# A change to a kernel

A Trainium2 kernel in Tile for eight cores. Each change is traced through the code before it is run; then its result is given, and at the end why.

## The inputs

From the reference program:

~~~python
D_MODEL = 1024
BATCH = 1
SEQ = 128
DEPTH = 2
DEC_BATCH = 1
DEC_SEQ = 128
PAST_LEN = 128
GRID_W = 64
N_MIXERS = 2
N_CONV_LAYERS = (DEPTH + 1) // 2
N_ATTN_LAYERS = DEPTH // 2
CONV_WIDTH = 31
CONV_PAD = CONV_WIDTH // 2
N_HEADS = 16
N_KV_HEADS = 4
HEAD_DIM = 64
GQA_GROUP = N_HEADS // N_KV_HEADS
ATTN_WIDTH = N_HEADS * HEAD_DIM
WINDOW = 128
BAND_BLOCK = WINDOW
ROPE_THETA = 10000.0
ROPE_PAIRS = HEAD_DIM // 4
N_EXPERTS = 64
N_EXPERT_GROUPS = 8
TOPK_GROUPS = 4
TOP_K = 8
D_EXPERT = 256
D_SHARED = 256
ROUTED_SCALE = 2.5
MOE_BLOCK = 128
NORM_EPS = 1e-6
N_ADA = 6
kernel_name = 'hybrid_conv_swa_moe_diffusion_step'
~~~

The reference program's inputs, by name, type and shape, before any split over the cores:

~~~text
x_prompt: bfloat16 [1, 128, 1024]
x_sample: bfloat16 [1, 128, 1024]
cache_k: bfloat16 [1, 1, 128, 4, 64]
cache_v: bfloat16 [1, 1, 128, 4, 64]
c: bfloat16 [1, 1024]
c_ctx: bfloat16 [1024]
ada_w: bfloat16 [2, 1024, 6144]
ada_b: bfloat16 [2, 6144]
norm_mix: bfloat16 [2, 1024]
norm_ffn: bfloat16 [2, 1024]
conv_w1: bfloat16 [1, 1024, 2048]
conv_b1: bfloat16 [1, 2048]
conv_dw: bfloat16 [1, 31, 1024]
conv_dw_b: bfloat16 [1, 1024]
conv_norm: bfloat16 [1, 1024]
conv_w2: bfloat16 [1, 1024, 1024]
conv_b2: bfloat16 [1, 1024]
attn_wqkv: bfloat16 [1, 1024, 1536]
attn_q_norm: bfloat16 [1, 64]
attn_k_norm: bfloat16 [1, 64]
attn_sink: bfloat16 [1, 16]
attn_wo: bfloat16 [1, 1024, 1024]
router_w: bfloat16 [2, 1024, 64]
router_bias: bfloat16 [2, 64]
exp_w_gate: bfloat16 [2, 64, 1024, 256]
exp_w_up: bfloat16 [2, 64, 1024, 256]
exp_w_down: bfloat16 [2, 64, 256, 1024]
sh_w_gate: bfloat16 [2, 1024, 256]
sh_w_up: bfloat16 [2, 1024, 256]
sh_w_down: bfloat16 [2, 256, 1024]
~~~

## The kernel

This version passes the check below.

~~~python
import numpy as np
import concourse.bass as bass
from concourse import mybir
from concourse.kernels.custom_comms.mesh import tile_mesh_allgather_device, tile_mesh_alltoall_device
BF = mybir.dt.bfloat16
F32 = mybir.dt.float32
ACT = mybir.ActivationFunctionType
ALU = mybir.AluOpType
AX = mybir.AxisListType
M8 = ("core_a", "core_b", "hbm")
G = [list(range(8))]
EPS = 1e-6
NE = 8
NPE = 21
WINDOW = 1.95
def input_shard_spec():
    return {
        "ada_w": (None, None, M8),
        "ada_b": (None, M8),
        "conv_dw": (None, None, M8),
        "conv_dw_b": (None, M8),
        "cache_k": (None, None, None, ("core_a", "core_b"), None),
        "cache_v": (None, None, None, ("core_a", "core_b"), None),
        "attn_sink": (None, M8),
        "exp_w_gate": (None, M8, None, None),
        "exp_w_up": (None, M8, None, None),
        "exp_w_down": (None, M8, None, None),
        "sh_w_gate": (None, None, M8),
        "sh_w_up": (None, None, M8),
        "sh_w_down": (None, M8, None),
    }
def _rope_tables():
    inv = 10000.0 ** (-np.arange(16, dtype=np.float32) / np.float32(16))
    t = np.arange(128)
    row, col = (t // 64).astype(np.float32), (t % 64).astype(np.float32)
    out = np.zeros((128, 2, 64), np.float32)
    for i, pos in enumerate((row, col)):
        ang = pos[:, None] * inv[None, :].astype(np.float32)
        c, s = np.cos(ang), np.sin(ang)
        o = 32 * i
        out[:, 0, o:o + 16] = c
        out[:, 0, o + 16:o + 32] = c
        out[:, 1, o:o + 16] = -s
        out[:, 1, o + 16:o + 32] = s
    return out.reshape(128, 128)
class Clock:
    def __init__(self):
        self.free, self.ready, self.by = dict.fromkeys("VAPT", 0.0), {}, {}
        self.defer, self.pending = False, 0
    def start(self, t):
        self.free = dict.fromkeys("VAPT", t)
        self.ready = {k: min(v, t) if self.by.get(k) else v for k, v in self.ready.items()}
    def exchange(self, out, in_, dur):
        self.ready[out.name] = self.ready.get(in_.name, 0.0) + dur
        self.by[out.name] = "X"
class Op:
    def __init__(self, clock, eng, what, f, args, kw):
        self.c, self.eng, self.f, self.args, self.kw = clock, eng, f, args, kw
        aps = [a for a in list(args) + list(kw.values()) if hasattr(a, "free_size")]
        out = self.out = kw.get("out", aps[0])
        self.reads = [a.name for a in aps if a is not out] + ([out.name] if what == "matmul" and not kw.get("start") else [])
        n = 1
        for d in out.shape[1:]:
            n *= d
        psum = any("PS" in str(a.space) for a in aps)
        if eng == "T":
            self.dur = max(0.03, 1.23 * n / 2400.0)
            if aps[1].dtype == F32 and what == "matmul":
                self.dur = 4 * max(0.05, self.dur)
        elif eng == "V":
            self.dur = 0.07 + n / 960.0 * (0.5 if what == "tensor_copy" and not psum else 1.0)
        elif eng == "A":
            self.dur = (0.05 if psum else 0.093) + n / 1200.0
        else:
            self.dur = 0.12 + n / 500.0 + (0.35 if ALU.pow in args else 0.0)
        self.after = 0.0
        clock.pending += 1
    def start(self):
        c = self.c
        t = max(c.free[self.eng], self.after)
        for a in self.reads:
            by = c.by.get(a)
            t = max(t, c.ready.get(a, 0.0) + (0.0 if by == self.eng == "T" else 0.13 if by == self.eng else 0.2))
        return t
    def __call__(self):
        c = self.c
        t = self.start() + self.dur
        c.free[self.eng] = c.ready[self.out.name] = t
        c.by[self.out.name] = self.eng
        if self.kw.get("accum_out") is not None:
            c.ready[self.kw["accum_out"].name] = t
        c.pending -= 1
        return self.f(*self.args, **self.kw)
class Timed:
    def __init__(self, clock, eng, name):
        self._c, self._e, self._n = clock, eng, name
    def __getattr__(self, what):
        f = getattr(self._e, what)
        if what in ("dma_start", "memset", "affine_select"):
            return f
        def call(*args, **kw):
            op = Op(self._c, self._n, what, f, args, kw)
            return op if self._c.defer else op()
        return call
class Loader:
    def __init__(self, tc, clock):
        self.tc, self.clock, self.sent, self.t = tc, clock, [], 16.0
    def __call__(self, out, in_, us=0.42):
        d = self.tc.nc.sync.dma_start(out=out, in_=in_)
        ahead, i = 0.0, len(self.sent) - 1
        while i >= 0 and ahead < WINDOW:
            ahead += self.sent[i][1]
            i -= 1
        if ahead >= WINDOW and i >= 0:
            self.tc.add_manual_dep(
                d.ins, self.sent[i][0].ins.name,
                mybir.DependencyInfo(mybir.DependencyClass.Sync, mybir.DependencyReason.DATA),
                reason="load depth")
        self.sent.append((d, us))
        self.t += 1.14 * us
        self.clock.ready[out.name] = self.t + 2.0
        return d
def kernel(tc, ins, outs):
    nc = tc.nc
    E = mybir.EngineType
    with (
        tc.sbuf_pool(name="const", bufs=1) as cp,
        tc.sbuf_pool(name="wk", bufs=1) as wk,
        tc.sbuf_pool(name="b2x", bufs=3) as b2x,
        tc.sbuf_pool(name="b2y", bufs=3) as b2y,
        tc.sbuf_pool(name="f4x", bufs=3) as f4x,
        tc.sbuf_pool(name="f4y", bufs=3) as f4y,
        tc.sbuf_pool(name="ew", bufs=8) as ewp,
        tc.sbuf_pool(name="sgp", bufs=4) as sgp,
        tc.sbuf_pool(name="hp", bufs=3) as hp,
        tc.psum_pool(name="accp", bufs=1) as accp,
        tc.psum_pool(name="bankx", bufs=2) as bankx,
        tc.psum_pool(name="banky", bufs=2) as banky,
        tc.psum_pool(name="bankm", bufs=2) as bankm,
        tc.manual_schedule(engines={E.PE, E.DVE, E.Activation}),
    ):
        pid = nc.sync.partition_id()
        pidv = nc.vector.partition_id()
        pidp = nc.gpsimd.partition_id()
        clock = Clock()
        load = Loader(tc, clock)
        V, A_, P_, T = (Timed(clock, e, n) for e, n in
                        ((nc.vector, "V"), (nc.scalar, "A"), (nc.gpsimd, "P"), (nc.tensor, "T")))
        at = [0]
        def bank(shape=(128, 512), dt=F32):
            return (bankx, banky, bankm)[at[0]].tile(list(shape), dt, name="bk")
        def f4():
            return (f4x, f4y)[at[0]].tile([128, 8, 129], F32, name="f4")
        def b2():
            return (b2x, b2y)[at[0]].tile([128, 8, 128], BF, name="b2")
        turns = [0, 0, 0]
        def turn(s):
            turns[s] ^= 1
            return f"x{s}{turns[s]}"
        def gather(s, out, in_):
            tile_mesh_allgather_device(tc, out, in_, "R p f -> S p R f", replica_groups=G, stream=turn(s))
            clock.exchange(out, in_, 3.0)
        def kp(a):
            return a.rearrange("(k p) f -> p k f", p=128)
        def ew():
            return ewp.tile([128, 3, 2048], BF, name="ew")
        early = ew()[:].rearrange("p a b -> p (a b)")
        xt = early[:, 0:2048].rearrange("p (s f) -> p s f", s=2)
        dg = early[:, 2048:2048 + 31 * 128].rearrange("p (j f) -> p j f", j=31)
        r8 = lambda a: a.rearrange("(r c) -> r c", c=128)
        va = wk.tile([28, 128], BF, name="va")
        vb_ = wk.tile([75, 128], BF, name="vbb")
        A_.dma_start(out=va[0:8], in_=r8(ins["c_ctx"][:]))
        A_.dma_start(out=va[8:16], in_=r8(ins["c"][0]))
        A_.dma_start(out=va[16:28], in_=ins["ada_b"].rearrange("l (r c) -> (l r) c", c=128))
        aw = [ew()[:].rearrange("p a b -> p (a b)").rearrange("p (k f) -> p k f", k=8) for l in range(2)]
        awv = [kp(ins["ada_w"][l]) for l in range(2)]
        sy = nc.sync
        for q in range(4):
            sy.dma_start(out=aw[0][:, 2 * q:2 * q + 2], in_=awv[0][:, 2 * q:2 * q + 2])
        sy.dma_start(out=xt[:, 0], in_=ins["x_prompt"][0])
        sy.dma_start(out=xt[:, 1], in_=ins["x_sample"][0])
        P_.dma_start(out=vb_[43:59], in_=ins["norm_mix"].rearrange("l (r c) -> (l r) c", c=128))
        b1 = ins["conv_b1"][0].rearrange("(h r c) -> h r c", h=2, c=128)
        w1 = wk.tile([128, 8, 2, 128], BF, name="w1")
        w1v = ins["conv_w1"][0].rearrange("(k p) (h c) -> p k h c", p=128, h=2)
        for h in range(2):
            for q in range(2):
                k4 = slice(4 * q, 4 * q + 4)
                load(w1[:, k4, 1 - h], w1v[:, k4, 1 - h, bass.ds(pid * 128, 128)], 0.73)
        P_.dma_start(out=vb_[0:31], in_=ins["conv_dw"][0])
        P_.dma_start(out=vb_[59:75], in_=ins["norm_ffn"].rearrange("l (r c) -> (l r) c", c=128))
        P_.dma_start(out=vb_[32:40], in_=r8(ins["conv_norm"][0]))
        sy.dma_start(out=vb_[31:32], in_=ins["conv_dw_b"][:, :])
        sy.dma_start(out=vb_[40:41], in_=r8(ins["conv_b2"][0])[bass.ds(pid, 1)])
        sy.dma_start(out=vb_[41:42], in_=b1[0, bass.ds(pid, 1)])
        sy.dma_start(out=vb_[42:43], in_=b1[1, bass.ds(pid, 1)])
        w2 = wk.tile([128, 8, 128], BF, name="w2")
        for q in range(2):
            k4 = slice(4 * q, 4 * q + 4)
            load(w2[:, k4], kp(ins["conv_w2"][0])[:, k4, bass.ds(pid * 128, 128)], 0.73)
        rw = [wk.tile([128, 8, 64], BF, name=f"rw{l}") for l in range(2)]
        shg = [wk.tile([128, 8, 64], BF, name=f"shg{l}") for l in range(2)]
        shd = [wk.tile([64, 1024], BF, name=f"shd{l}") for l in range(2)]
        def load_small(l):
            load(rw[l][:], kp(ins["router_w"][l]), 0.73)
            load(shg[l][:, :, 0:32], kp(ins["sh_w_gate"][l]))
            load(shg[l][:, :, 32:64], kp(ins["sh_w_up"][l]))
            load(shd[l][32:64], ins["sh_w_down"][l])
        load_small(0)
        rb = wk.tile([128, 2, 64], BF, name="rb")
        load(rb[:], ins["router_bias"][:, :].partition_broadcast(128))
        for q in range(8):
            load(aw[1][:, q:q + 1], awv[1][:, q:q + 1], 0.6)
        def load_expert(l, e):
            w = ew()
            load.t = max(load.t, clock.free["T"])
            for i, nm in enumerate(("exp_w_gate", "exp_w_up")):
                d = w[:, i].rearrange("p (k f) -> p k f", k=8)
                v = kp(ins[nm][l, e])
                for q in range(4):
                    load(d[:, 2 * q:2 * q + 2], v[:, 2 * q:2 * q + 2])
            d = w[:, 2].rearrange("p (k f) -> p k f", k=2)
            v = kp(ins["exp_w_down"][l, e])
            for q in range(2):
                for h in range(2):
                    load(d[:, q, 512 * h:512 * h + 512], v[:, q, 512 * h:512 * h + 512])
            return w
        side = {}
        experts = [[load_expert(0, e) for e in range(NE)], []]
        load_small(1)
        wq = wk.tile([128, 8, 256], BF, name="wq")
        wqv = kp(ins["attn_wqkv"][0])
        for q in range(2):
            k4 = slice(4 * q, 4 * q + 4)
            load(wq[:, k4, 0:128], wqv[:, k4, bass.ds(pid * 128, 128)], 0.73)
        kvh = pid // 2
        load(wq[:, :, 128:192], wqv[:, :, bass.ds(kvh * 64 + 1024, 64)], 0.73)
        load(wq[:, :, 192:256], wqv[:, :, bass.ds(kvh * 64 + 1280, 64)], 0.73)
        wo = wk.tile([128, 8, 128], BF, name="wo")
        for q in range(2):
            k4 = slice(4 * q, 4 * q + 4)
            load(wo[:, k4], kp(ins["attn_wo"][0])[:, k4, bass.ds(pid * 128, 128)], 0.73)
        kc = wk.tile([128, 2, 64], BF, name="kc")
        vc = wk.tile([128, 64], BF, name="vc")
        for i in range(2):
            load(kc[:, i], ins["cache_k"][0, 0, :, 0])
        load(vc[:], ins["cache_v"][0, 0, :, 0])
        nw = wk.tile([128, 3, 64], BF, name="nw")
        load(nw[:, 0], ins["attn_q_norm"][0].partition_broadcast(128))
        load(nw[:, 1], ins["attn_q_norm"][0].partition_broadcast(128))
        load(nw[:, 2], ins["attn_k_norm"][0].partition_broadcast(128))
        snk = wk.tile([128, 2], BF, name="snk")
        load(snk[:], ins["attn_sink"][0].partition_broadcast(128))
        rope_d = nc.inline_tensor(_rope_tables(), name="rope_tab")
        rope = wk.tile([128, 2, 64], F32, name="rope")
        load(rope[:].rearrange("p a b -> p (a b)"), rope_d[:, :])
        ident_f = cp.tile([128, 128], F32, name="ident_f")
        P_.memset(ident_f[:], 0.0)
        P_.affine_select(out=ident_f[:], in_=ident_f[:], compare_op=ALU.not_equal, fill=1.0, base=0,
                         pattern=[[-1, 128]], channel_multiplier=1)
        ident = cp.tile([128, 128], BF, name="ident")
        V.tensor_copy(ident[:], ident_f[:])
        pick = cp.tile([4, 2], F32, name="pick")
        V.tensor_tensor(pick[:], ident_f[0:4, 0:2], ident_f[0:4, 2:4], ALU.add)
        one = cp.tile([128, 1], BF, name="one")
        V.memset(one[:], 1.0)
        mhalf = cp.tile([128, 1], F32, name="mhalf")
        V.memset(mhalf[:], -0.5)
        upad = [wk.tile([128, 2, 158], BF, name=f"upad{s}") for s in range(2)]
        uf = [wk.tile([128, 158], F32, name=f"uf{s}") for s in range(2)]
        for s in range(2):
            V.memset(upad[s][:], 0.0)
            V.memset(uf[s][:], 0.0)
        vp = bank((128, 28), BF)
        T.transpose(vp[:], va[:], ident[0:28, 0:28])
        vec = cp.tile([128, 28], F32, name="vec")
        V.tensor_copy(vec[:], vp[:])
        sc32 = cp.tile([128, 16], F32, name="sc32")
        A_.activation(sc32[:], vec[:, 0:16], ACT.Silu)
        sc = cp.tile([128, 2, 16], BF, name="sc")
        V.tensor_copy(sc[:, 0], sc32[:])
        V.tensor_tensor(sc[:, 1], sc32[:], sc[:, 0], ALU.subtract)
        scv = sc[:].rearrange("p x (s k) -> p k x s", s=2)
        vec2 = cp.tile([128, 75], F32, name="vec2")
        def ada_own(l):
            ps = bank((128, 6, 4))
            for k in range(8):
                for j in range(6):
                    yield T.matmul(ps[:, j].rearrange("p (x s) -> p x s", x=2), aw[l][:, k, 128 * j:128 * j + 128], scv[:, k],
                             start=(k == 0 and j == 0), stop=(k == 7), skip_group_check=True)
            own = wk.tile([128, 6, 2], F32, name=f"adao{l}")
            yield V.tensor_tensor(own[:], ps[:, :, 0:2],
                            vec[:, 16 + 6 * l:22 + 6 * l].unsqueeze(2).to_broadcast([128, 6, 2]), ALU.add)
            yield V.tensor_tensor(own[:], own[:], ps[:, :, 2:4], ALU.add)
            al = cp.tile([128, 8, 12], F32, name=f"ada{l}")
            gather(2, al[:], own[:].rearrange("p j s -> p (j s)"))
            return al
        def ada_use(l, al):
            av = al[:].rearrange("p r (j s) -> p (r j) s", s=2)
            A = []
            sh = []
            for n, (shift, scale, gcol) in enumerate(((0, 1, 43 + 8 * l), (3, 4, 59 + 8 * l))):
                a = cp.tile([128, 8, 2], F32, name=f"A{l}{n}")
                yield V.scalar_tensor_tensor(a[:], av[:, 8 * scale:8 * scale + 8], 1.0,
                                       vec2[:, gcol:gcol + 8].unsqueeze(2).to_broadcast([128, 8, 2]), ALU.add, ALU.mult)
                A.append(a)
                st = cp.tile([128, 8, 4], BF, name=f"sh{l}{n}")
                sh.append(st)
            mine = cp.tile([128, 6, 1, 2], F32, name=f"mine{l}")
            def rest():
                for n, shift in enumerate((0, 3)):
                    s_ = av[:, 8 * shift:8 * shift + 8]
                    yield V.tensor_copy(sh[n][:, :, 0:2], s_)
                    yield V.tensor_tensor(sh[n][:, :, 2:4], s_, sh[n][:, :, 0:2], ALU.subtract)
                yield V.tensor_copy(mine[:], av.rearrange("p (i r) s -> p i r s", r=8)[:, :, bass.ds(pidv, 1)])
            return (av, mine[:, :, 0], A, sh), rest
        def now(gen):
            try:
                while True:
                    next(gen)
            except StopIteration as stop:
                return stop.value
        def rstd_r(s, ssum):
            r = wk.tile([128, 1], F32, name=f"rstd{s}")
            yield V.tensor_scalar(r[:], ssum, 1.0 / 1024.0, EPS, ALU.mult, ALU.add)
            yield P_.tensor_tensor(r[:], r[:], mhalf[:], ALU.pow)
            return r
        def gathered_r(s, full):
            ssum = wk.tile([128, 1], F32, name=f"ssum{s}")
            yield V.tensor_reduce(ssum[:], full[:, :, 128], AX.X, ALU.add)
            return (yield from rstd_r(s, ssum[:]))
        def r_bcast(s, r):
            ps = bank((128, 128))
            yield T.matmul(ps[:], r[:].to_broadcast([128, 128]), ident_f[:], start=True, stop=True)
            rs = wk.tile([128, 128], F32, name=f"rs{s}")
            yield A_.copy(rs[:], ps[:])
            return rs
        def exchange(s, own):
            sq = wk.tile([128, 128], BF, name=f"sqo{s}")
            yield A_.square(sq[:], own[:, 0:128])
            ps = bank((128, 1))
            yield T.matmul(ps[:], sq[:], one[:], start=True, stop=True)
            yield V.tensor_copy(own[:, 128:129], ps[:])
            full = f4()
            gather(s, full[:], own[:])
            return full
        def scale_split(s, full, A):
            ya, hi, lo = f4(), b2(), b2()
            for q in range(4):
                sl = slice(2 * q, 2 * q + 2)
                yield V.tensor_tensor(ya[:, sl, 0:128], full[:, sl, 0:128], A[:, sl, s:s + 1].to_broadcast([128, 2, 128]), ALU.mult)
                yield A_.copy(hi[:, sl], ya[:, sl, 0:128])
                if q < 2:
                    yield P_.tensor_tensor(lo[:, sl], ya[:, sl, 0:128], hi[:, sl], ALU.subtract)
            for q in range(2, 4):
                sl = slice(2 * q, 2 * q + 2)
                yield V.tensor_tensor(lo[:, sl], ya[:, sl, 0:128], hi[:, sl], ALU.subtract)
            return hi, lo
        def bcast_shift(sh, w, n, name):
            ps = bank((4, n))
            for d in range(8):
                yield T.matmul(ps[:], sh[:, d], w[:, d], start=(d == 0), stop=(d == 7))
            row = wk.tile([4, n], F32, name="row" + name)
            yield V.tensor_copy(row[:], ps[:])
            ps2 = bank((128, 2, n))
            for s in range(2):
                yield T.matmul(ps2[:, s], pick[:, s:s + 1].to_broadcast([4, 128]), row[:], start=True, stop=True)
            out = cp.tile([128, 2, n], F32, name=name)
            yield V.tensor_copy(out[:], ps2[:])
            return out
        rwf = wk.tile([128, 8, 64], F32, name="rwf")
        def moe_pre(l, s, ada, full, shrw, box):
            av, mine, A, sh = ada
            def t(shape, name):
                return wk.tile(list(shape), F32, name=f"{name}{s}")
            r = yield from gathered_r(s, full)
            ya = f4()
            for q in range(4):
                sl = slice(2 * q, 2 * q + 2)
                yield V.tensor_tensor(ya[:, sl, 0:128], full[:, sl, 0:128], A[1][:, sl, s:s + 1].to_broadcast([128, 2, 128]), ALU.mult)
            rs = yield from r_bcast(s, r)
            lg = bank((128, 64))
            for d in range(8):
                yield T.matmul(lg[:], ya[:, d, 0:128], rwf[:, d], start=(d == 0), stop=(d == 7))
            th = t((128, 64), "th")
            yield V.scalar_tensor_tensor(th[:], lg[:], r[:], shrw[:, s], ALU.mult, ALU.add)
            yield A_.activation(th[:], th[:], ACT.Tanh, scale=0.5)
            h = wk.tile([128, 8, 128], BF, name=f"h{s}")
            def hpart(qs):
                for q in qs:
                    sl = slice(2 * q, 2 * q + 2)
                    yield V.tensor_mul(full[:, sl, 0:128], full[:, sl, 0:128], rs[:].unsqueeze(1).to_broadcast([128, 2, 128]))
                    for d in range(2 * q, 2 * q + 2):
                        yield A_.activation(h[:, d], full[:, d, 0:128], ACT.Identity, bias=av[:, 24 + d, s:s + 1], scale=A[1][:, d, s:s + 1])
            yield from hpart((0,))
            scr = t((128, 64), "scr")
            yield V.tensor_scalar(scr[:], th[:], 0.5, 0.5, ALU.mult, ALU.add)
            ch = t((128, 64), "ch")
            yield V.tensor_tensor(ch[:], scr[:], rb[:, l], ALU.add)
            yield from hpart((1,))
            m8 = t((128, 8, 8), "m8")
            chg = ch[:].rearrange("p (g e) -> p g e", e=8)
            for q in range(8):
                yield V.max(m8[:, q], chg[:, q])
            yield from hpart((2,))
            gs = t((128, 8), "gs")
            yield V.tensor_tensor(gs[:], m8[:, :, 0], m8[:, :, 1], ALU.add)
            yield from hpart((3,))
            box["h"] = h
            g8 = t((128, 8), "g8")
            yield V.max(g8[:], gs[:])
            gm = t((128, 8), "gm")
            yield V.tensor_scalar(gm[:], gs[:], g8[:, 3:4], -1e30, ALU.is_lt, ALU.mult)
            yield V.tensor_tensor(chg, chg, gm[:].unsqueeze(2).to_broadcast([128, 8, 8]), ALU.add)
            t8 = t((128, 8), "t8")
            W = t((128, 64), "W")
            den = t((128, 1), "den")
            yield V.max(t8[:], ch[:])
            yield V.scalar_tensor_tensor(W[:], ch[:], t8[:, 7:8], scr[:], ALU.is_ge, ALU.mult, accum_out=den[:])
            rd = t((128, 1), "rd")
            yield V.reciprocal(rd[:], den[:])
            wo_ = t((128, 8), "wown")
            yield V.tensor_scalar(wo_[:], W[:, bass.ds(pidv * 8, 8)], rd[:], 1.25, ALU.mult, ALU.mult)
            whl = wk.tile([128, 2, 8], BF, name=f"whl{s}")
            yield V.tensor_copy(whl[:, 0], wo_[:])
            yield V.tensor_tensor(whl[:, 1], wo_[:], whl[:, 0], ALU.subtract)
            wb = wk.tile([128, 8, 128], F32, name=f"wb{s}")
            for e4 in range(0, 8, 4):
                bp = bank((128, 4, 128))
                for e in range(e4, e4 + 4):
                    for x in range(2):
                        yield T.matmul(bp[:, e - e4], whl[:, x, e:e + 1].to_broadcast([128, 128]), ident[:], start=(x == 0), stop=(x == 1))
                yield A_.copy(wb[:, e4:e4 + 4], bp[:])
            box["wb"] = wb
        def moe_matmuls(l, s, box, accs):
            while "h" not in box:
                yield
            h = box["h"]
            sp = bank((64, 128))
            for d in range(8):
                yield T.matmul(sp[:], shg[l][:, d], h[:, d], start=(d == 0), stop=(d == 7))
            box["sp"] = sp
            gus, hh = box["gu"], box["hh"]
            def half(e, gu, i):
                ww = experts[l][e][:, i].rearrange("p (k f) -> p k f", k=8)
                for f in range(2):
                    for k in range(8):
                        yield T.matmul(gu[:, 2 * i + f], ww[:, k, 128 * f:128 * f + 128], h[:, k], start=(k == 0), stop=(k == 7))
            def down(e):
                wd = experts[l][e][:, 2].rearrange("p (k f) -> p k f", k=2)
                if e == 0:
                    while side.get("posted", 0) < 2 * l + s:
                        yield
                    accs.extend(accp.tile([128, 4, 128], F32, name=f"acc{i}") for i in range(2))
                    for d in range(8):
                        yield T.matmul(accs[d // 4][:, d % 4], shd[l][32:64, 128 * d:128 * d + 128], box["sh"][32:64],
                                       start=(d % 4 == 0), stop=False, skip_group_check=True)
                for d in range(8):
                    for f in range(2):
                        yield T.matmul(accs[d // 4][:, d % 4], wd[:, f, 128 * d:128 * d + 128], hh[e][:, f], start=False,
                                       stop=(e == NE - 1 and f == 1), skip_group_check=True)
                if (l, s) == (0, 1):
                    experts[1].append(load_expert(1, e))
            n = e = 0
            while e < NE:
                if e < len(hh) and (e + 2 <= n or n == NE):
                    yield from down(e)
                    e += 1
                    box["down"] = e
                elif n < NE and n < 2 + box.get("gated", 0):
                    gu = bank((128, 4, 128))
                    yield from half(n, gu, 0)
                    yield from half(n, gu, 1)
                    gus.append(gu)
                    n += 1
                else:
                    yield
            box["done"] = True
        def moe_middle(l, s, box):
            while "sp" not in box:
                yield
            sp = box["sp"]
            sh_s = wk.tile([64, 2, 128], F32, name="sh_s")
            yield A_.activation(sh_s[32:64, 0], sp[0:32], ACT.Tanh, scale=0.5)
            yield A_.mul(sh_s[32:64, 1], sp[0:32], 0.5)
            sh_h = wk.tile([64, 128], BF, name="sh_h")
            yield V.scalar_tensor_tensor(sh_s[32:64, 0], sh_s[32:64, 0], 1.0, sh_s[32:64, 1], ALU.add, ALU.mult)
            yield V.tensor_tensor(sh_h[32:64], sp[32:64], sh_s[32:64, 0], ALU.mult)
            box["sh"] = sh_h
            glu, e = [], 0
            while e < NE:
                n = len(glu)
                if n < NE and n < e + 4 and n < len(box["gu"]):
                    gu = box["gu"][n]
                    sg = sgp.tile([128, 2, 128], F32, name="sg")
                    yield A_.activation(sg[:], gu[:, 0:2], ACT.Tanh, scale=0.5)
                    yield V.scalar_tensor_tensor(sg[:], sg[:], 1.0, gu[:, 0:2], ALU.add, ALU.mult)
                    yield V.tensor_tensor(sg[:], sg[:], gu[:, 2:4], ALU.mult)
                    glu.append(sg)
                    box["gated"] = n + 1
                elif e < n and "wb" in box and e < 3 + box.get("down", 0):
                    hh = hp.tile([128, 2, 128], BF, name="hh")
                    yield V.tensor_tensor(hh[:], glu[e][:], box["wb"][:, e:e + 1].to_broadcast([128, 2, 128]), ALU.mult)
                    box["hh"].append(hh)
                    e += 1
                else:
                    yield
        def moe_post(s, acc, mine, own):
            pt = b2()
            yield V.tensor_copy(pt[:, 0:4], acc[0][:])
            yield A_.copy(pt[:, 4:8], acc[1][:])
            side["posted"] = side.get("posted", 0) + 1
            rx = b2()
            tile_mesh_alltoall_device(tc, rx[:], pt[:], replica_groups=G, stream=turn(s))
            clock.exchange(rx[:], pt[:], 2.8)
            rp = bank((128, 128))
            for q in range(8):
                yield T.matmul(rp[:], ident[:], rx[:, q], start=(q == 0), stop=(q == 7))
            yield V.scalar_tensor_tensor(own[:, 0:128], rp[:], mine[:, 5, s:s + 1], own[:, 0:128], ALU.mult, ALU.add)
        al0 = now(ada_own(0))
        own = [cp.tile([128, 129], F32, name=f"own{s}") for s in range(2)]
        y0, rr0 = [], []
        for s in range(2):
            at[0] = s
            xsq = b2()
            xss = wk.tile([128, 1], F32, name=f"xss{s}")
            A_.activation(xsq[:].rearrange("p a b -> p (a b)"), xt[:, s], ACT.Square, accum_out=xss[:])
            y = f4()
            xp = bank((128, 8, 128), BF)
            for d in range(8):
                T.transpose(xp[:, d], xt[:, s, 128 * d:128 * d + 128], ident[:])
            V.tensor_copy(y[:, 0:4, 0:128], xp[:, 0:4])
            A_.copy(y[:, 4:8, 0:128], xp[:, 4:8])
            rr0.append(xss)
            y0.append(y)
        vp2 = bank((128, 75), BF)
        T.transpose(vp2[:], vb_[:], ident[0:75, 0:75])
        V.tensor_copy(vec2[:], vp2[:])
        ada0, rest0 = now(ada_use(0, al0))
        av0, mine0, A0, sh0 = ada0
        cb = wk.tile([128, 2, 2], F32, name="cb")
        def mix_residual(s, mine, mp):
            yield V.scalar_tensor_tensor(own[s][:, 0:128], mp[:], mine[:, 2, s:s + 1], own[s][:, 0:128], ALU.mult, ALU.add)
        gb = [wk.tile([128, 1], F32, name=f"gb{s}") for s in range(2)]
        def conv_layer(s):
            hi, lo = yield from scale_split(s, y0[s], A0[0])
            r0 = yield from rstd_r(s, rr0[s][:])
            yield P_.tensor_copy(own[s][:, 0:128].unsqueeze(1), y0[s][:, bass.ds(pidp, 1), 0:128])
            up_ = bank((128, 2, 128))
            def part(src_, x, half, ks):
                for k in ks:
                    yield T.matmul(up_[:, half], w1[:, k, half], src_[:, k], start=(x == 0 and k == 0 and half == 1),
                             stop=(x == 1 and k == 7), skip_group_check=True)
            yield from part(hi, 0, 1, range(8))
            yield from part(hi, 0, 0, range(8))
            yield from part(lo, 1, 1, range(8))
            yield from part(lo, 1, 0, range(8))
            if s == 0:
                yield from rest0()
                bp = bank((128, 2, 4))
                for half in range(2):
                    for k in range(8):
                        yield T.matmul(bp[:, half], w1[:, k, half], sh0[0][:, k],
                                 start=(k == 0), stop=(k == 7))
                yield V.tensor_tensor(cb[:], bp[:, :, 0:2], vec2[:, 41:43].unsqueeze(2).to_broadcast([128, 2, 2]), ALU.add)
                yield V.tensor_tensor(cb[:], cb[:], bp[:, :, 2:4], ALU.add)
                yield V.tensor_scalar(cb[:], cb[:], 0.5, None, ALU.mult)
            rs0 = yield from r_bcast(s, r0)
            gt = f4()[:].rearrange("p a b -> p (a b)")[:, 0:256].rearrange("p (a b) -> p a b", a=2)
            yield V.tensor_tensor(gt[:, 1], up_[:, 1], rs0[:], ALU.mult)
            yield A_.activation(gt[:, 1], gt[:, 1], ACT.Tanh, bias=cb[:, 1, s:s + 1], scale=0.5)
            yield V.scalar_tensor_tensor(gt[:, 0], up_[:, 0], 0.5, rs0[:], ALU.mult, ALU.mult)
            yield V.tensor_scalar(gt[:, 0], gt[:, 0], cb[:, 0, s:s + 1], None, ALU.add)
            u = uf[s][:, 15:143]
            yield V.scalar_tensor_tensor(u, gt[:, 1], 1.0, gt[:, 0], ALU.add, ALU.mult)
            yield V.tensor_copy(upad[s][:, 0, 15:143], u)
            yield V.tensor_tensor(upad[s][:, 1, 15:143], u, upad[s][:, 0, 15:143], ALU.subtract)
            cps = bank((128, 128))
            dwo = wk.tile([128, 129], F32, name=f"dwo{s}")
            dc = [wk.tile([128, 128], F32, name=f"dc{s}{i}") for i in range(2)]
            pe = [(x, j) for j in range(NPE) for x in range(2)]
            dv = list(range(NPE, 31))
            n = 4
            for i in range(n):
                for x, j in pe[len(pe) * i // n:len(pe) * (i + 1) // n]:
                    while side.get("dg", -1) < j:
                        yield
                    yield T.matmul(cps[:], dg[:, j], upad[s][:, x, j:j + 128], start=(x == 0 and j == 0), stop=(x == 1 and j == NPE - 1))
                for j in dv[len(dv) * i // n:len(dv) * (i + 1) // n]:
                    c = dc[(j - NPE) % 2]
                    if j == NPE:
                        yield V.tensor_scalar(c[:], uf[s][:, j:j + 128], vec2[:, j:j + 1], vec2[:, 31:32], ALU.mult, ALU.add)
                    elif j == NPE + 1:
                        yield V.tensor_scalar(c[:], uf[s][:, j:j + 128], vec2[:, j:j + 1], None, ALU.mult)
                    else:
                        yield V.scalar_tensor_tensor(c[:], uf[s][:, j:j + 128], vec2[:, j:j + 1], c[:], ALU.mult, ALU.add)
            yield V.tensor_tensor(dc[0][:], dc[0][:], dc[1][:], ALU.add)
            yield V.tensor_tensor(dwo[:, 0:128], cps[:], dc[0][:], ALU.add)
            dwa = yield from exchange(s, dwo)
            yield V.tensor_scalar(gb[s][:], mine0[:, 2, s:s + 1], vec2[:, 40:41], None, ALU.mult)
            yield V.tensor_scalar(own[s][:, 0:128], own[s][:, 0:128], gb[s][:], None, ALU.add)
            if s == 0:
                yield V.tensor_copy(rwf[:], rw[0][:])
                side["shrw0"] = yield from bcast_shift(sh0[1], rw[0], 64, "shrw0")
            else:
                side["al1"] = yield from ada_own(1)
            r = yield from gathered_r(s, dwa)
            rs = yield from r_bcast(s, r)
            sv, hi, lo = f4(), b2(), b2()
            qs = [slice(2 * q, 2 * q + 2) for q in range(4)]
            def parts(q, eng):
                yield V.tensor_copy(hi[:, qs[q]], sv[:, qs[q], 0:128])
                yield eng.tensor_tensor(lo[:, qs[q]], sv[:, qs[q], 0:128], hi[:, qs[q]], ALU.subtract)
            for q in range(4):
                yield V.tensor_mul(sv[:, qs[q], 0:128], dwa[:, qs[q], 0:128], rs[:].unsqueeze(1).to_broadcast([128, 2, 128]))
                for d in range(2 * q, 2 * q + 2):
                    yield A_.activation(sv[:, d, 0:128], sv[:, d, 0:128], ACT.Silu, scale=vec2[:, 32 + d:33 + d])
                if q == 2:
                    yield from parts(0, P_)
            yield from parts(1, P_)
            yield from parts(2, V)
            yield from parts(3, V)
            mp = bank((128, 128))
            for x, src_ in enumerate((hi, lo)):
                for k in range(8):
                    yield T.matmul(mp[:], w2[:, k], src_[:, k], start=(x == 0 and k == 0), stop=(x == 1 and k == 7))
            yield from mix_residual(s, mine0, mp)
            full = yield from exchange(s, own[s])
            yield from moe_pre(0, s, ada0, full, side["shrw0"], pre0[s])
        def layer1_params():
            ada1, rest1 = yield from ada_use(1, side["al1"])
            yield from rest1()
            shq = yield from bcast_shift(ada1[3][0], wq, 256, "shq")
            side["shrw1"] = yield from bcast_shift(ada1[3][1], rw[1], 64, "shrw1")
            snkf = wk.tile([128, 2], F32, name="snkf")
            yield V.tensor_copy(snkf[:], snk[:])
            yield A_.activation(wk.tile([128, 2], F32, name="exps")[:], snkf[:], ACT.Exp, scale=0.0)
            kcT = wk.tile([128, 128], F32, name="kcT")
            tc_ = bank((128, 128), BF)
            yield T.transpose(tc_[:], kc[:].rearrange("p a d -> p (a d)"), ident[:])
            yield V.tensor_copy(kcT[:], tc_[:])
            side["snkf"], side["kcT"], side["shq"], side["ada1"] = snkf, kcT, shq, ada1
        def attention(s, full):
            while "ada1" not in side or (s == 1 and "oa" not in side):
                yield
            mine1, A1, shq, snkf, kcT = side["ada1"][1], side["ada1"][2], side["shq"], side["snkf"], side["kcT"]
            nwf = nw[:].rearrange("p h d -> p (h d)")
            def t(shape, name, dt=F32):
                big = {"pb": [128, 2, 256], "pT": [128, 2, 2, 128], "oo": [128, 256]}.get(name, list(shape))
                ap = wk.tile(big, dt, name=f"at_{name}" + (str(s) if name == "oa" else ""))
                return ap[tuple(slice(0, d) for d in shape)]
            r = yield from gathered_r(s, full)
            hi, lo = yield from scale_split(s, full, A1[0])
            qp = bank((128, 256))
            for x, src_ in enumerate((hi, lo)):
                for k in range(8):
                    yield T.matmul(qp[:], src_[:, k], wq[:, k], start=(x == 0 and k == 0), stop=(x == 1 and k == 7))
            qkv = t((128, 256), "qkv")
            yield V.scalar_tensor_tensor(qkv[:], qp[:], r[:], shq[:, s], ALU.mult, ALU.add)
            sq = t((128, 192), "asq")
            yield A_.square(sq[:], qkv[:, 0:192])
            qw = t((128, 192), "qw")
            yield V.tensor_tensor(qw[:], qkv[:, 0:192], nwf, ALU.mult)
            ss = t((128, 3), "ass")
            yield V.tensor_reduce(ss[:], sq[:].rearrange("p (h d) -> p h d", h=3), AX.X, ALU.add)
            yield V.tensor_scalar(ss[:], ss[:], 1.0 / 64.0, EPS, ALU.mult, ALU.add)
            yield P_.tensor_tensor(ss[:], ss[:], mhalf[:].to_broadcast([128, 3]), ALU.pow)
            vb = t((128, 64), "vb", BF)
            yield A_.copy(vb[:], qkv[:, 192:256])
            qkb = t((128, 256), "qkb")
            ssb = ss[:].unsqueeze(2).to_broadcast([128, 3, 64])
            h3 = lambda a: a.rearrange("p (h d) -> p h d", h=3)
            if s == 0:
                yield V.tensor_tensor(h3(qkb[:, 0:192]), h3(qw[:]), ssb, ALU.mult)
            else:
                t1 = t((128, 192), "t1")
                t2 = t((128, 192), "t2")
                yield V.tensor_tensor(h3(t1[:]), h3(qw[:]), rope[:, 0].unsqueeze(1).to_broadcast([128, 3, 64]), ALU.mult)
                qs = qw[:].rearrange("p (h g two d) -> p h g two d", h=3, two=2, d=16)
                ts = t2[:].rearrange("p (h g two d) -> p h g two d", h=3, two=2, d=16)
                rs_ = rope[:, 1].rearrange("p (g two d) -> p g two d", two=2, d=16)
                for two in range(2):
                    for g_ in range(2):
                        yield V.tensor_tensor(ts[:, :, g_, two], qs[:, :, g_, 1 - two],
                                        rs_[:, g_, two].unsqueeze(1).to_broadcast([128, 3, 16]), ALU.mult)
                yield V.tensor_tensor(t1[:], t1[:], t2[:], ALU.add)
                yield V.tensor_tensor(h3(qkb[:, 0:192]), h3(t1[:]), ssb, ALU.mult)
            yield A_.copy(qkb[:, 192:256], qkb[:, 128:192])
            qkT = t((128, 2, 128), "qkT")
            tp = bank((128, 2, 128))
            for i in range(2):
                yield T.transpose(tp[:, i], qkb[:, 128 * i:128 * i + 128], ident_f[:])
            yield V.tensor_copy(qkT[:], tp[:])
            n = 128 * (s + 1)
            pb = t((128, 2, n), "pb", BF)
            mx = t((128, 2), "mx")
            nm = t((128, 2), "nm")
            den = t((128, 2), "aden")
            es = t((128, 2), "es")
            p32 = f4()[:].rearrange("p a b -> p (a b)")[:, 0:2 * n].rearrange("p (a b) -> p a b", a=2)
            sp = [bank((128, n)) for hh in range(2)]
            for hh in range(2):
                rr = slice(64 * hh, 64 * hh + 64)
                yield T.matmul(sp[hh][:, 0:128], qkT[rr, 0], qkT[rr, 1], start=True, stop=True)
                if s == 1:
                    yield T.matmul(sp[hh][:, 128:256], qkT[rr, 0], kcT[rr], start=True, stop=True)
            for hh in range(2):
                yield V.tensor_reduce(mx[:, hh:hh + 1], sp[hh][:], AX.X, ALU.max)
            yield V.scalar_tensor_tensor(mx[:], mx[:], 0.125, snkf[:], ALU.mult, ALU.max)
            yield V.tensor_scalar(nm[:], mx[:], -1.0, None, ALU.mult)
            for hh in range(2):
                yield A_.activation(p32[:, hh], sp[hh][:], ACT.Exp, bias=nm[:, hh:hh + 1], scale=0.125, accum_out=den[:, hh:hh + 1])
            for hh in range(2):
                yield A_.activation(es[:, hh:hh + 1], snkf[:, hh:hh + 1], ACT.Exp, bias=nm[:, hh:hh + 1])
            yield V.tensor_tensor(es[:], es[:], den[:], ALU.add)
            yield V.reciprocal(es[:], es[:])
            yield V.tensor_tensor(pb[:], p32, es[:].unsqueeze(2).to_broadcast([128, 2, n]), ALU.mult)
            m = s + 1
            pT_ps = bank((128, 2, m, 128), BF)
            for hh in range(2):
                for i in range(m):
                    yield T.transpose(pT_ps[:, hh, i], pb[:, hh, 128 * i:128 * i + 128], ident[:])
            pT = t((128, 2, m, 128), "pT", BF)
            yield V.tensor_copy(pT[:], pT_ps[:])
            op = bank((128, 128))
            for hh in range(2):
                rr = slice(64 * hh, 64 * hh + 64)
                yield T.matmul(op[rr], vb[:], pT[:, hh, 0], start=True, stop=(s == 0))
                if s == 1:
                    yield T.matmul(op[rr], vc[:], pT[:, hh, 1], start=False, stop=True)
            w = 256 if s == 0 else 128
            oo = t((128, w), "oo", BF)
            if s == 0:
                yield A_.copy(oo[:, 128:192], qkb[:, 128:192])
                yield A_.copy(oo[:, 192:256], vb[:])
            yield V.tensor_copy(oo[:, 0:128], op[:])
            oa = t((128, 8, w), "oa", BF) if s == 0 else b2()
            gather(s, oa[:], oo[:])
            if s == 0:
                side["oa"] = oa
                yield A_.copy(rwf[:], rw[1][:])
            mp = bank((128, 128))
            for k in range(8):
                yield T.matmul(mp[:], wo[:, k], oa[:, k, 0:128], start=(k == 0), stop=(k == 7))
            yield from mix_residual(s, mine1, mp)
            return (yield from exchange(s, own[s]))
        def chain(s, acc):
            yield from moe_post(s, acc, mine0, own[s])
            full = yield from exchange(s, own[s])
            full = yield from attention(s, full)
            yield from moe_pre(1, s, side["ada1"], full, side["shrw1"], pre1[s])
        def final(s, acc):
            yield from moe_post(s, acc, side["ada1"][1], own[s])
            tp = bank((128, 128))
            yield T.transpose(tp[:], own[s][:, 0:128], ident_f[:])
            ob = wk.tile([128, 128], BF, name=f"ob{s}")
            yield V.tensor_copy(ob[:], tp[:])
            oall = b2()
            gather(s, oall[:], ob[:])
            nc.sync.dma_start(out=outs[s][0], in_=oall[:].rearrange("p r f -> p (r f)"))
        pre = [[{"gu": [], "hh": []} for s in range(2)] for l in range(2)]
        pre0, pre1 = pre
        def run(programs):
            live = [[g, n, None] for n, g in enumerate(programs)]
            idle = 0
            bias = [-0.4, -0.2, 0.0, -0.05, 0.1, -0.3]
            while live:
                if "done" in pre0[0]:
                    bias[1] = -0.4
                elif "h" in pre0[0]:
                    bias[1] = 1.0
                for one in list(live):
                    if one[2] is None:
                        at[0] = min(one[1], 2)
                        try:
                            one[2] = next(one[0])
                        except StopIteration:
                            live.remove(one)
                        assert clock.pending == sum(o[2] is not None for o in live)
                heads = [one for one in live if one[2] is not None]
                idle = 0 if heads else idle + 1
                assert idle < 9
                if heads:
                    one = min(heads, key=lambda one: (one[2].start() + bias[one[1]], one[1]))
                    one[2]()
                    one[2] = None
        acc = [[[], []], [[], []]]
        def done(l, s):
            while "done" not in pre[l][s]:
                yield
        def stream(s):
            yield from conv_layer(s)
            if s == 1:
                yield from layer1_params()
            yield from done(0, s)
            yield from chain(s, acc[0][s])
            yield from done(1, s)
            yield from final(s, acc[1][s])
        def matmuls():
            for l in range(2):
                for s in range(2):
                    yield from moe_matmuls(l, s, pre[l][s], acc[l][s])
        def middles():
            for l in range(2):
                for s in range(2):
                    yield from moe_middle(l, s, pre[l][s])
        def diagonals():
            for j in range(NPE):
                if j % 3 == 2:
                    yield A_.activation(dg[:, j], ident[:], ACT.Copy, scale=vec2[:, j:j + 1])
                else:
                    yield V.tensor_scalar(dg[:, j], ident[:], vec2[:, j:j + 1], None, ALU.mult)
                side["dg"] = j
        def warm():
            scratch = bank()
            while "h" not in pre0[0]:
                op = T.matmul(scratch[:], ident[:], w2[:, 0:4], start=True, stop=True)
                op.after = clock.free["T"] + 0.25
                yield op
        clock.start(21.0)
        clock.defer = True
        run([stream(0), stream(1), matmuls(), middles(), warm(), diagonals()])
        oa = side["oa"]
        nc.sync.dma_start(out=outs[2][0, 0], in_=oa[:, 0:8:2, 128:192])
        nc.sync.dma_start(out=outs[3][0, 0], in_=oa[:, 0:8:2, 192:256])
~~~

## The check

Each version is built for the chip and then run in the instruction-level simulator with its race detector on. The run must end, and the outputs must be finite and agree with the reference within bounds. A version can fail by a data race, a semaphore race, a deadlock, NaN or inf, wrong values, a read of memory that it has not written, or a refusal by the build. The simulator fills memory that was never written with NaN and refuses most reads of bytes that still belong to an earlier tile. Tile gives a tile its slot at its first write; tiles of one tag take their slots in the order in which the code first writes them, while other ready work may be reordered; a deadlock over slots is found when the kernel is built.

## Change 1, to the kernel above

~~~diff
--- before.py
+++ after.py
@@ -75,9 +75,9 @@
             self.dur = 0.12 + n / 500.0 + (0.35 if ALU.pow in args else 0.0)
         self.after = 0.0
         clock.pending += 1
-    def start(self):
+    def start(self, aged=False):
         c = self.c
-        t = max(c.free[self.eng], self.after)
+        t = self.after if aged else max(c.free[self.eng], self.after)
         for a in self.reads:
             by = c.by.get(a)
             t = max(t, c.ready.get(a, 0.0) + (0.0 if by == self.eng == "T" else 0.13 if by == self.eng else 0.2))
@@ -468,7 +468,7 @@
                     yield from down(e)
                     e += 1
                     box["down"] = e
-                elif n < NE and n < 2 + box.get("gated", 0):
+                elif n < NE and n < 2 + box.get("gated", 0) and (n < 5 or "al1" in side):
                     gu = bank((128, 4, 128))
                     yield from half(n, gu, 0)
                     yield from half(n, gu, 1)
@@ -764,12 +764,12 @@
         def run(programs):
             live = [[g, n, None] for n, g in enumerate(programs)]
             idle = 0
-            bias = [-0.4, -0.2, 0.0, -0.05, 0.1, -0.3]
+            bias = [-0.4, 0.3, 0.0, -0.05, 0.1, -0.3]
             while live:
                 if "done" in pre0[0]:
                     bias[1] = -0.4
                 elif "h" in pre0[0]:
-                    bias[1] = 1.0
+                    bias[1] = 0.5
                 for one in list(live):
                     if one[2] is None:
                         at[0] = min(one[1], 2)
@@ -782,7 +782,7 @@
                 idle = 0 if heads else idle + 1
                 assert idle < 9
                 if heads:
-                    one = min(heads, key=lambda one: (one[2].start() + bias[one[1]], one[1]))
+                    one = min(heads, key=lambda one: (one[2].start(one[1] == 1) + bias[one[1]], one[1]))
                     one[2]()
                     one[2] = None
         acc = [[[], []], [[], []]]
~~~

### Trace

1. The diff, hunk by hunk.
 - `Op.start(aged=False)`: when aged, the engine's free time is dropped, leaving `self.after` and operand readiness. No buffer changes.
 - `moe_matmuls`: a new `gu` tile (`bankm`, tag `bk`, 2 slots) for n ≥ 5 also needs `"al1" in side`.
 - `bias[1]`: -0.2 becomes 0.3, and 1.0 becomes 0.5 once `h` exists.
 - `run`: program 1, which is `stream(1)`, is ranked with the aged key.
 The result is a different issue order on PE, DVE and Activation. No shape, index or operand changes.

2. Is the aged call legal, and does it corrupt the clock? `one[1]` is the program number and `one[2]` an `Op`, so `start(True)` is well formed. `__call__` uses `self.start()` unaged, so completion times still include engine occupancy.

3. Why 5? `ew` has 8 slots. First writes take `early`, `aw[0]`, `aw[1]`, then experts 0..4 fill the remaining five. Experts 5, 6 and 7 reuse `early`, `aw[0]`, `aw[1]`. `early` holds `dg`, read by both streams' conv matmuls; `aw[1]` is read by `ada_own(1)`. With PE in program order, `half(5)` ahead of stream 1's conv would deadlock. `side["al1"]` is assigned after `yield from ada_own(1)`, itself after stream 1's conv taps. Stream 0's taps precede its own `h`. So at n = 5 every reader of those three slots is already issued.

4. Can the gate never open? Stream 1 reaches `al1` needing `dg` from `diagonals()`, `cb` from stream 0, and loads issued before the expert loads (`w1`, `aw[1]`). None needs expert 5. While n = 5, `down(e)` runs for e+2 ≤ 5, then `matmuls` yields None; stream 1 still supplies heads, so `idle < 9` holds. For (0,1) and layer 1 the key already exists.

5. Could stream 1 read `cb` before stream 0 writes it? Both do 32 matmuls of about 0.066 us. Stream 0's PE key is free - 0.4; stream 1's accumulating matmul key is its own last finish + 0.3, since `reads` includes the output when start is false. Stream 1 gets about one matmul per 0.7 us until stream 0 finishes. Stream 0 then needs 5 DVE operations, 16 matmuls of 0.03 us and 3 DVE operations, while stream 1 still has about 1.8 us of matmuls, a broadcast and a multiply. `cb` is issued first.

6. `side["shrw0"]` and `rwf`: stream 0 produces them during its first exchange wait; stream 1 needs them only after two exchanges of its own. The overwrite `A_.copy(rwf[:], rw[1][:])` lies behind `while "ada1" not in side`, which follows `moe_pre(0, 1, ...)` in stream 1. That order is structural.

7. `bankm` slots: scratch, sp, gu0, gu1 in order of first write. gu0 needs scratch or sp released. Could the pending warm matmul be issued after gu0? When `h` appears at key k, sp's key is about k + 0.8 (ACT duration 0.2 and crossing 0.2 on a start of k + 0.4). Warm's next key is about k + 0.5 after its own last, and stream 1 cannot push PE far ahead because its chained key follows its own finish. Warm goes first, by a thin margin.

8. gu1 needs sp's reads. `moe_middle` gets its first sp operation in the same pass; gu0 takes about 2.1 us on PE, while the two ACT and two DVE operations take about 1 us. Aged stream 1 can insert some DVE taps, but each later key waits for its previous result plus 0.5. A cycle would need the sp reads to slip past gu1 behind an operation waiting on later PE work; the figures leave room. For n ≥ 2 the `gated` count closes it.

9. Other pools: `b2y`, `f4y` and `banky` serve only stream 1, whose own order is unchanged. `sgp` and `hp` keep n < e+4 and e < 3+down. The accumulators keep the `posted` wait. Shared `at_` tags keep the `oa` gate.

10. Weighing: with the writes issued ahead of the reads (steps 5 and 6), data order is tracked by Tile, so the real exposure is a slot deadlock. The riskiest access is expert 5's load into `early`, closed by `n < 5 or "al1" in side`; steps 7 and 8 rest on estimated timing but show slack. The forecast is a pass, with deadlock as the leading alternative.

Verdict before the run: it passes the check (chance of passing: 77 in 100).

### Result

The version passed the check.

## Why change 1 passed

A near version deadlocked:

~~~text
concourse.bass_interp.DeadlockException: Deadlock detected!
Tile ew_282 (needed by I-283, InstDMACopy from kernel.py::109) is waiting for a slot of tag 'ew' (without tag= or offset=, a tile's tag is its name) of pool 'ew' (bufs=8); all of that tag's slots are held by ew_148, ew_191, ew_204, ew_217, ew_230, ew_243, ew_256, ew_269.
If the tiles on a line above must be live at the same time, raise bufs= for their tag or give some of them another tag.
Core 0, ins I-289, InstDMACopy from kernel.py::109 deadlocked waiting for instruction I-283, InstDMACopy from kernel.py::109 to complete in instruction I-289
[cut]
~~~

From that version to this one:

~~~diff
--- before.py
+++ after.py
@@ -469,5 +469,5 @@
                     e += 1
                     box["down"] = e
-                elif n < NE and n < 2 + box.get("gated", 0):
+                elif n < NE and n < 2 + box.get("gated", 0) and (n < 5 or "al1" in side):
                     gu = bank((128, 4, 128))
                     yield from half(n, gu, 0)
~~~

The easiest place to break is the reuse of tag `ew`, `bufs=8`. Eleven tiles pass through it by the end of `load_expert(0, 7)`: `early`, `aw[0]`, `aw[1]` and eight experts. Three experts therefore need the first three tiles released. `aw[0]` is last read by `ada_own(0)`, before `run`. `early` holds `dg`, read by the conv taps of both streams. `aw[1]` is read by `ada_own(1)`, which stream 1 issues after its taps.

In the near version the wait is on ew_282. An expert takes 13 ids (one tile, twelve loads), so ew_191 to ew_269 are experts 0 to 6 and ew_282 is expert 7. Counting 33 loads and 9 tiles back from ew_191 makes ew_148 likely `aw[1]`. Expert 7 thus waits for `ada_own(1)` to be issued and finished, while `half(7, ...)` most likely stood before those matmuls in PE's manual order.

`(n < 5 or "al1" in side)` prevents that. `side["al1"]` is set only after `yield from ada_own(1)`, so every matmul on experts 5 to 7 of layer 0 is issued after the last readers of `early` and `aw[1]`. The deciding rule, a slot is reused only after its holder's readers, is shown by the message and the kernel's manual order.

On a chip. No chip run of this version is shown, and a pass in the simulator leaves that open.

The trace in hindsight. Step 3 decided it: `al1` follows the taps and `ada_own(1)`, so the gate covers all three reused tiles.

Step 3, "First writes take `early`, `aw[0]`, `aw[1]`": `aw[0]` is loaded before `xt` is written into `early`. Also "`half(5)` ahead of stream 1's conv would deadlock": `aw[0]` is free after `ada_own(0)`, so one expert beyond the fifth has a slot anyway. The near run had experts 5 and 6 holding slots and only expert 7 waiting.

Step 10, "expert 5's load into `early`": the binding reuse was expert 7's, likely of `aw[1]`.

Step 9, "serve only stream 1": `vp2` also takes a `banky` tile, before `run`.

Steps 5, 7 and 8 rested on estimated timing; the pass settles for this version that `cb` came first and that no slot cycle arose.

To carry over. When a change to issue priorities in a manually scheduled kernel delays one program, list the tiles whose slots later tiles of the tag reuse and check that their last accesses, reads or writes, are issued before any work needing the reusing tiles. A gate on a flag set after those readers closes it whatever the timing estimates say.
